# A change to a kernel

A Trainium2 kernel in raw Bass. Each change is traced through the code before it is run; then its result is given, and at the end why.

## The inputs

From the reference program:

~~~python
D_MODEL = 1024
BATCH = 1
SEQ = 256
DEPTH = 2
GRID_W = 64
CTX_LEN = 256
D_SSM = 512
SSM_GROUP = 16
N_SSM_GROUPS = D_SSM // SSM_GROUP
SSM_STATE = 64
D_CONV = 512
CONV_WIDTH = 31
CONV_PAD = CONV_WIDTH // 2
D_MIX = D_SSM + D_CONV
D_IN = D_SSM + 2 * D_CONV
D_FF = 2816
N_EXPERTS = 8
TOP_K = 2
D_FF_EXPERT = 2816
N_MOD = 6
EPS = 1e-6
DT_MIN = 1e-3
DT_MAX = 1e-1
kernel_name = "hybrid_s5_conformer_moe_dit"
~~~

The reference program's inputs, by name, type and shape:

~~~text
x: float32 [1, 256, 1024]
c: float32 [1, 1024]
ctx: float32 [1, 256, 1024]
c_ctx: float32 [1024]
w_ada: float32 [2, 1024, 6144]
b_ada: float32 [2, 6144]
g_pre_mix: float32 [2, 1024]
g_post_mix: float32 [2, 1024]
g_pre_ffn: float32 [2, 1024]
g_post_ffn: float32 [2, 1024]
w_in: float32 [2, 1024, 1536]
ssm_lam_re: float32 [2, 2, 32, 64]
ssm_lam_im: float32 [2, 2, 32, 64]
ssm_log_dt: float32 [2, 2, 32]
ssm_b_re: float32 [2, 2, 32, 64, 16]
ssm_b_im: float32 [2, 2, 32, 64, 16]
ssm_c_re: float32 [2, 2, 32, 16, 64]
ssm_c_im: float32 [2, 2, 32, 16, 64]
ssm_d: float32 [2, 512]
ssm_w_glu: float32 [2, 512, 512]
ssm_b_glu: float32 [2, 512]
conv_w: float32 [2, 31, 512]
conv_b: float32 [2, 512]
conv_ln_g: float32 [2, 512]
conv_ln_b: float32 [2, 512]
w_out: float32 [2, 1024, 1024]
ffn_w_gate: float32 [1, 1024, 2816]
ffn_w_up: float32 [1, 1024, 2816]
ffn_w_down: float32 [1, 2816, 1024]
moe_w_router: float32 [1, 1024, 8]
moe_b_router: float32 [1, 8]
moe_w_gate: float32 [1, 8, 1024, 2816]
moe_w_up: float32 [1, 8, 1024, 2816]
moe_w_down: float32 [1, 8, 2816, 1024]
~~~

## The kernel

This version passes the check below. Parts that the changes do not touch are left out, as marked.

~~~python
from contextlib import ExitStack
import concourse.bass as bass
from concourse import mybir
ALU = mybir.AluOpType
ACT = mybir.ActivationFunctionType
AX_X = mybir.AxisListType.X
F32 = mybir.dt.float32
I32 = mybir.dt.int32
U32 = mybir.dt.uint32
P = 128
HP = 64
TWO_PI = 6.283185307179586
# ... lines 13 to 18 left out
def hybrid_backbone(nc, x, c, ctx_in, c_ctx, w_ada, b_ada, g_pre_mix, g_post_mix, g_pre_ffn, g_post_ffn, w_in,
# ... lines 20 to 22 left out
    _, S, D = x.shape
    T = 2 * S
    L = w_ada.shape[0]
    KC = D // P
    DS = ssm_d.shape[1]
    MC = DS // P
    G, NS, GH = b_re.shape[2:]
    Q = G // 2
    HQ = Q // 2
    CL = P // GH
    NJ = T // CL
    NB = 8
    CW = conv_w.shape[1]
# ... lines 36 to 39 left out
    NE = router_w.shape[2]
    FE = moe_gate.shape[3]
    EPS = 1e-6
    LAT = slice(S, T)
    ALL = slice(0, T)
    assert (S, D, L, DS, G, NS, GH, FN) == (256, 1024, 2, 512, 32, 64, 16, 22) and FE == FF
    with ExitStack() as stack:
        sems = {}
        def sem(name):
            if name not in sems:
                sems[name] = stack.enter_context(nc.semaphore(name))
            return sems[name]
        def sb(name, shape, dt=F32):
            return stack.enter_context(nc.sbuf_tensor(name, shape, dt))
        hT = sb("hT", [P, KC, T])
# ... lines 55 to 60 left out
        ps = stack.enter_context(nc.psum_tensor("ps", [P, 8, 512], F32))
        def view(start, dims, names):
            size = 1
            for d in dims:
                size *= d
            return work[:, start:start + size].rearrange(f"p ({names}) -> p {names}", **dict(zip(names.split(), dims)))
# ... lines 67 to 92 left out
        hid = view(4608, [FN, T], "f t")
        NH = NE // 2
# ... lines 95 to 101 stand in the diff
        hs = view(5376, [2, D], "b f")
# ... lines 103 to 118 stand in the diff
        before = sb("before", [P, P])
        eyeh = sb("eyeh", [P, GH])
# ... lines 121 to 128 left out
        iota_s = aw[:].rearrange("p r l d q b -> p (r l d q b)")[:, 0:NSLOTS]
# ... lines 130 to 140 left out
        norms = sb("norms", [P, 4 * T])
        sq = norms[:, 0:2 * T].rearrange("p (b t) -> p b t", b=2)
# ... lines 143 to 149 stand in the diff
        dg = sb("dg", [P, 4, P])
        wr = sb("wr", [P, KC, NE])
# ... lines 152 to 162 left out
        rank = sb("rank", [P, NE])
        cap = sb("cap", [P, NE])
        slot0 = sb("slot0", [P, NE])
        rel = sb("rel", [P, 2, NE])
# ... lines 167 to 173 left out
        far = sb("far", [P, 2])
        most = sb("most", [P, 1])
# ... lines 176 to 208 left out
        def cols(w, a, b, at=0):
            return at, w.shape[0] // P, b - a, w[:, a:b].rearrange("(k p) n -> p k n", p=P)
        FU = FN // 2
        FH = KC // 2
# ... lines 213 to 227 left out
        steps, used, at = [], [], {}
# ... lines 229 to 283 left out
        def streams(cs):
            return [(1, LAT)] if cs == LAT else [(0, slice(0, S)), (1, LAT)]
        flat_pad = apad[:].rearrange("p m i t -> p (m i t)")[:, 0:2 * D]
# ... lines 287 to 296 stand in the diff
        END = (5, 6, 0, 1)
        assert LAST >= NW
        def big(i):
# ... lines 300 to 305 stand in the diff
            return 2 if big(i) else 1
        def piece(i, j):
# ... lines 308 to 320 stand in the diff
                return [(slice(0, P), 0, 0, 768)]
            return [(slice(0, P), 0, 0, w // 2), (slice(0, TP * (w // 256)), 512, w // 2, 256)]
        NBUF = 12
        gate_end, down_end, up_end, turned = [], [], [], []
        n_blocks = n_parts = 0
        for i in range(NI):
# ... lines 327 to 331 left out
            n_blocks += KC // 2
            up_end.append(n_blocks)
            n_parts += parts(i)
# ... lines 335 to 342 stand in the diff
                b = aT[:].rearrange("p k t -> p (k t)")[:, 2048 * (n - 8):2048 * (n - 8) + 2048]
            else:
                b = norms[:] if n == 10 else Sg.rearrange("p i r s -> p (i r s)")
            return b.rearrange("p (k n) -> p k n", k=2)
        def result(q):
# ... lines 348 to 354 stand in the diff
        def tables_k(queue, l, h, qq):
            n = 4 * l + 2 * h + qq
# ... lines 357 to 370 left out
        def _(sp):
            def load(n):
                if n >= 3:
                    name, count = used[n - 3]
                    sp.wait_ge(sem(name), count)
                if n in grouped:
                    src = by_group(grouped[n][0:DS], 0)
                    for k in range(MC):
                        sp.dma_start(weights(n)[:, k, :], src[k // 2, k % 2]).then_inc(sem(f"ring_in{n % 3}"), 16)
                    if grouped[n].shape[0] > DS:
                        sp.dma_start(weights(n)[:, MC:KC, :], grouped[n][DS:].rearrange("(k p) n -> p k n", p=P))\
                            .then_inc(sem(f"ring_in{n % 3}"), 16)
                    return
                for i, (_, _, _, src) in enumerate(steps[n]):
                    sp.dma_start(weights(n, i), src).then_inc(sem(f"ring_in{n % 3}"), 16)
# ... lines 386 to 397 left out
            sp.dma_start(rows_v[96 + KC:96 + 2 * KC], c[0].rearrange("(c p) -> c p", p=P)).then_inc(r, 16)
            for i, src in enumerate((ctx_in, x)):
                sp.dma_start(xin[:, 2 * i:2 * i + 2, :], src[0].rearrange("(i p) n -> p i n", p=P)).then_inc(sem("x_in"), 16)
# ... lines 401 to 404 left out
            sp.wait_ge(sem("rows_in"), 16 * 13)
            sp.wait_ge(sem("more_rows_in"), 16 * 4)
            for n in range(len(steps)):
# ... lines 408 to 415 left out
                if n == at["down"] + 2:
                    sp.wait_ge(sem("ffn_p"), 14 * FU)
# ... lines 418 to 431 stand in the diff
                    if r not in expert:
                        expert[r] = sp.value_load(by_rank[0:1, r:r + 1], min_val=0, max_val=NE - 1)
                    one = bass.ds(expert[r], 1)
# ... lines 435 to 442 left out
                load_down(n, NI - 1, load, expert)
            def load_down(n, i, load, expert):
# ... lines 445 to 451 stand in the diff
            sp.wait_ge(sem("ranked"), 1)
            experts(0, who_i)
            sp.wait_ge(sem("routed"), 2)
# ... lines 455 to 457 left out
            for q in range(4):
                tt, g = divmod(q, 2)
                sp.wait_ge(sem("rows_out"), q + 1)
                sp.dma_start(out[0, tt * P:(tt + 1) * P, 512 * g:512 * g + 512], result(q)).then_inc(sem("out_done"), 16)
            sp.wait_ge(sem("out_done"), 64)
        @block.gpsimd
        def _(pool):
# ... lines 465 to 470 left out
            pool.memset(ident[:], 0.0).then_inc(n, 1)
# ... lines 472 to 475 left out
            def load_c(l):
                for i, w in enumerate((c_re, c_im)):
                    for q in range(HQ):
                        src = w[l].rearrange("d (f q a) h p -> q a h (d f) p", f=2, a=2)[q]
# ... lines 480 to 502 left out
        def _(act):
# ... lines 504 to 622 left out
            for l in range(L):
# ... lines 624 to 748 left out
                if l == 0:
                    for b in range(2 * FU):
# ... lines 751 to 755 left out
                        if b % 2 == 0:
                            for i, n in enumerate((4, 7)):
                                act.wait_ge(sem("ffn_c"), 7 * b + n)
                                act.activation(sg[:, i, :], sg[:, i, :], ACT.Silu).then_inc(sem("ffn_silu"), 1)
# ... lines 760 to 771 left out
            act.activation(arow.rearrange("p (b n) -> p b n", b=2), ps[:, 6:8, :], ACT.Copy).then_inc(sem("arow_copied"), 1)
            def experts(ph):
                b0, t0, i0, p0 = ph * n_blocks, ph * n_parts, ph * NI, ph * NH
                for k in range(KC):
                    act.wait_ge(sem("gathered"), KC * ph + k + 1)
                    b = 2 * (k % 4)
# ... lines 778 to 789 stand in the diff
                        if i >= 2:
                            act.wait_ge(sem("block_used"), b0 + down_end[i - 2])
                        nt, _, rows, t = piece(i, j)
                        act.activation(hTs[:, i % 2, t:t + nt, 0:rows],
                                       ps[:, 4, 0:P * nt].rearrange("p (t s) -> p t s", t=nt)[:, :, 0:rows],
                                       ACT.Copy).then_inc(sem("h_copied"), 1)
                def copy_y(p):
# ... lines 797 to 808 stand in the diff
                            .then_inc(sem(f"y_ready{g}"), 1)
                def copy_alone():
                    act.wait_ge(sem("block_used"), b0 + down_end[ALONE - 1])
# ... lines 812 to 820 stand in the diff
                        copy_turned(i - 1)
                    act.wait_ge(sem("block_used"), b0 + gate_end[i])
                    for rows, at_, to, n in hidden(i):
# ... lines 824 to 828 left out
                    if i == ALONE:
# ... lines 830 to 838 stand in the diff
            with act.If(over > 0):
                experts(1)
                act.wait_ge(sem("spread"), 2 * SPREADS)
            for tt in range(2):
                a, b = 2 * tt, 2 * tt + 1
                act.wait_ge(sem("spread"), 4 * NH + b + 1)
                act.activation(hs[:, tt, 512:D], ps[:, END[b], :], ACT.Square,
                               scale=D ** -0.5, accum_out=ssq[:, b:b + 1]).then_inc(sem("squared"), 1)
                act.wait_ge(sem("squared"), 3 * tt + 1)
                act.activation(ssq_e[:, tt:tt + 1], ssq[:, b:b + 1], ACT.Identity, bias=eps_t[:, 0:1]).then_inc(sem("squared"), 1)
                act.wait_ge(sem("y_scaled7"), a + 1)
                act.activation(hs[:, tt, 0:512], ps[:, END[a], :], ACT.Square,
                               scale=D ** -0.5, accum_out=ssq[:, a:a + 1]).then_inc(sem("squared"), 1)
                act.wait_ge(sem("squared"), 3 * tt + 3)
                act.activation(rms[:, tt:tt + 1], ssq[:, a:a + 1], ACT.Sqrt, bias=ssq_e[:, tt:tt + 1]).then_inc(sem("rms_ready"), 1)
        @block.tensor
        def _(pe):
            def mm(o, lhs, rhs, start=True, stop=True):
                return pe.matmul(o, lhs, rhs, start=start, stop=stop)
            def turn(o, i, n=P):
                return pe.transpose(o, i, ident[0:n, 0:n])
# ... lines 860 to 1236 left out
            def experts(ph):
                b0, t0, i0, p0 = ph * n_blocks, ph * n_parts, ph * NI, ph * NH
                n = b0
                if ph:
                    pe.wait_ge(sem("spread_added"), SPREADS)
                for k in range(KC):
                    if k >= 4:
                        pe.wait_ge(sem("moved"), MOVED * ph + k - 3)
# ... lines 1245 to 1248 left out
                    for lo, hi in ((0, 512), (512, NSLOTS)):
                        for tt in range(2):
                            if k == 0 and lo == 0:
                                pe.wait_ge(sem("selected"), 2 * ph + tt + 1)
                            last = mm(ps[:, b + lo // 512, 0:hi - lo], ftok[:, tt, P * k:P * k + P], Sel[:, tt, lo:hi], tt == 0, tt == 1)
                    last.then_inc(sem("gathered"), 1)
                def turn_gates():
                    pe.wait_ge(sem("gates_ready"), 2 * (ph + 1))
                    for i in range(4):
# ... lines 1258 to 1268 stand in the diff
                        pe.wait_ge(sem("h_copied"), t0 + turned[i] - parts(i) + j)
                    if i >= 6:
# ... lines 1271 to 1277 stand in the diff
                    def last_slots(n, d):
                        lhs = [xg[:, 2 * d + j, SLOT0[r] + HP:SLOT0[r + 1]] for j in range(2)]
                        for j in range(2):
                            for g in range(w // 256):
                                last = mm(ps[TP * g:TP * g + TP, bank + 1, 0:256], lhs[j],
# ... lines 1283 to 1289 stand in the diff
                        for j in range(2):
                            k = 2 * d + j
                            if heavy(i):
                                lhs = xg[:, k, P * r:P * r + P]
                                mm(ps[:, bank, :], lhs, b[:, j, 0:512], k == 0, k == KC - 1)
                                last = mm(ps[:, bank + 1, 0:w - 512], lhs, b[:, j, 512:w], k == 0, k == KC - 1)
                            elif big(i):
                                for g in range(2):
                                    for t in range(2):
# ... lines 1299 to 1304 stand in the diff
                                    last = mm(ps[HP * g:HP * g + HP, bank, 0:w // 2], lhs,
                                              b[:, j, w // 2 * g:w // 2 * g + w // 2], k == 0, k == KC - 1)
                        if heavy(i) or not big(i):
                            last.then_inc(sem("block_used"), 1)
# ... lines 1309 to 1313 left out
                def project_out(n, i):
                    (r, c), w = items[i], width(i)
                    pe.wait_ge(sem("h_copied"), t0 + turned[i])
                    if c == 0 and p0 + i // 6:
                        for g in range(2):
                            pe.wait_ge(sem(f"y_ready{g}"), 2 * (p0 + i // 6))
                    tiles, blocks = w // P, w // 256
                    def last_slots(n, d):
                        for t in (2 * d, 2 * d + 1):
                            for g in range(4):
                                last = mm(ps[TP * g:TP * g + TP, 6, 0:256], hTs[:, i % 2, 4 + t % 2, TP * (t // 2):TP * (t // 2) + TP],
# ... lines 1325 to 1336 stand in the diff
                                elif big(i):
                                    for e in range(0, HP, TP):
# ... lines 1339 to 1345 stand in the diff
                            last.then_inc(sem("block_used"), 1)
                        else:
# ... lines 1348 to 1350 left out
                def spread(p, q):
                    tt, g = q // 2, q % 2
                    if q < 2:
                        pe.wait_ge(sem(f"y_ready{q}"), 2 * (p0 + p + 1))
# ... lines 1355 to 1390 stand in the diff
                    def turn_last(d):
# ... lines 1392 to 1404 left out
                    if i == 1:
                        pe.wait_ge(sem("moved"), MOVED * (ph + 1))
# ... lines 1407 to 1412 left out
                        pe.wait_ge(sem("h_ready"), i0 + i)
# ... lines 1414 to 1421 stand in the diff
            with pe.If(over > 0):
# ... lines 1423 to 1425 left out
        def _(dve):
            count = [0]
            def link(ins):
                count[0] += 1
                ins.then_inc(sem("dve_chain"), 1)
                dve.wait_ge(sem("dve_chain"), count[0])
# ... lines 1432 to 1437 left out
            tt_, ts_, stt = dve.tensor_tensor, dve.tensor_scalar, dve.scalar_tensor_tensor
# ... lines 1439 to 1443 left out
            swapped, halves = [v.rearrange("x (m a c) -> x m a c", a=2, c=HP) for v in (rows_x, rows_w)]
# ... lines 1445 to 1765 left out
            for l in range(L):
# ... lines 1767 to 1877 left out
                if l == 0:
# ... lines 1879 to 1908 left out
                    for b in range(2 * FU):
# ... lines 1910 to 1916 left out
                        first, second = (hid[:, i, :], hid[:, FU + i, :]) if j else (sg[:, 0, :], sg[:, 1, :])
# ... lines 1918 to 1926 left out
                        if j:
                            dve.wait_ge(sem("ffn_silu"), 2 * i + 1)
                            tt_(first, first, sg[:, 0, :], ALU.mult).then_inc(sem("hid_ready"), 1)
                        combine(b, c22, p5, sum1, after=5)
                        combine(b, c21, product(4), sum1, product_of=4)
                        if j:
                            dve.wait_ge(sem("ffn_silu"), 2 * i + 2)
                            dve.wait_ge(sem("ffn_c"), 7 * b + 7)
                            tt_(second, second, sg[:, 1, :], ALU.mult).then_inc(sem("hid_ready"), 1)
# ... lines 1936 to 1941 left out
                            out_table(1, 0)
# ... lines 1943 to 1949 stand in the diff
            for i in range(2):
# ... lines 1951 to 1963 left out
            tt_(gw[:, :, 0:1], top[:, :, 1:2], top[:, :, 0:1], ALU.subtract).then_inc(sem("top2"), 1)
# ... lines 1965 to 1967 left out
            both = lambda v: v.rearrange("p (i e) -> p i e", i=1).broadcast_to([P, 2, NE])
# ... lines 1969 to 1971 left out
            place = ps[:, 5, 0:2 * NE].rearrange("p (i e) -> p i e", i=2)
            link(stt(key[:], totals, float(NE), iota_s[:, 0:NE], ALU.mult, ALU.subtract))
            link(tt_(above[:], across(key[:]), along(key[:]), ALU.is_gt))
            link(dve.tensor_reduce(rank[:], above[:], AX_X, ALU.add))
            link(tt_(above[:], across(rank[:]), along(iota_s[:, 0:NE]), ALU.is_equal))
            link(tt_(above[:], above[:], across(iota_s[:, 0:NE]), ALU.mult))
# ... lines 1978 to 1991 stand in the diff
                    link(tt_(slot_of[:], rel[:], both(slot0[:]), ALU.add))
                    link(tt_(slot_of[:], slot_of[:], late[:], ALU.add))
                    link(ts_(late[:], rel[:], float(HP + TP), float(SLOT0[NH] - SLOT0[2]), ALU.is_ge, ALU.mult))
# ... lines 1995 to 2003 left out
                for i in range(2):
                    link(ts_(pick, iota_s, mine[:, i, 0:1], None, ALU.is_equal))
# ... lines 2006 to 2034 stand in the diff
            link(dve.reciprocal(gw[:, :, 3:4], gw[:, :, 2:3]))
            link(tt_(gw[:, :, 2:3], gw[:, :, 1:2], gw[:, :, 3:4], ALU.mult))
# ... lines 2037 to 2043 stand in the diff
            def experts(ph):
                b0, i0, p0 = ph * n_blocks, ph * NI, ph * NH
                def copy_y(p):
# ... lines 2047 to 2061 stand in the diff
                for i in range(NI):
                    ended = NH - 1 if i == ALONE else i // 6 - 1 if i % 6 == 0 else -1
# ... lines 2064 to 2069 left out
                    dve.wait_ge(sem("block_used"), b0 + up_end[i])
                    for rows, at_, to, n in hidden(i):
                        o = hs[rows, i % 2, to:to + n]
                        last = tt_(o, o, ps[rows, 2:4, :].rearrange("p b n -> p (b n)")[:, at_:at_ + n], ALU.mult)
                    last.then_inc(sem("h_ready"), 1)
# ... lines 2075 to 2081 stand in the diff
            dve.wait_ge(sem("routed"), 1)
            over = dve.value_load(most_i[0:1, 0:1], min_val=0, max_val=S)
            experts(0)
            with dve.If(over > 0):
                for q in range(4):
                    dve.wait_ge(sem("spread"), 4 * NH + q + 1)
                    dve.tensor_copy(result(q), end_sum(q)).then_inc(sem("spread_added"), 1)
                dve.wait_ge(sem("spread_added"), SPREADS)
                select(1)
                gates(1)
                experts(1)
                dve.wait_ge(sem("spread"), 2 * SPREADS)
            def gained(q):
                dve.wait_ge(sem("spread"), 4 * NH + q + 1)
                if q % 2:
                    dve.wait_ge(sem("squared"), 3 * (q // 2) + 1)
                tt_(quarter_of(last_u[:, q, :]), end_sum(q), quarter_of(arow[:, 512 * (q % 2):512 * (q % 2) + 512]), ALU.mult)\
                    .then_inc(sem("y_scaled7"), 1)
            def root(tt):
                dve.wait_ge(sem("rms_ready"), tt + 1)
                dve.reciprocal(rrms[:, tt:tt + 1], rms[:, tt:tt + 1]).then_inc(sem("rrms_ready"), 1)
            def finish(q):
                tt, g = divmod(q, 2)
                dve.wait_ge(sem("y_scaled7"), q + 1)
                dve.wait_ge(sem("rrms_ready"), tt + 1)
# ... lines 2107 to 2122 left out
def kernel(**inputs):
# ... lines 2124 to 2129 left out
    for name in _INS:
        a = _np.ascontiguousarray(inputs[name])
        arrays[f"in_{name}_dram"] = a
        args.append(nc.dram_tensor(f"in_{name}_dram", a.shape, _mybir.dt.from_np(a.dtype), kind="ExternalInput").ap())
    for i, (shape, dtype) in enumerate(_OUTS):
        dt = _mybir.dt.from_np(_np.dtype(dtype))
        args.append(nc.dram_tensor(f"out_{i}_dram", shape, dt, kind="ExternalOutput").ap())
# ... lines 2137 to 2140 left out
~~~

## The check

Each version is built for the chip and then run in the instruction-level simulator with its race detector on. The run must end, and the outputs must be finite and agree with the reference within bounds. A version can fail by a data race, a semaphore race, a deadlock, NaN or inf, wrong values, a read of memory that it has not written, or a refusal by the build. The simulator fills memory that was never written with NaN and refuses most reads of bytes that still belong to an earlier tile.

## Change 1, to the kernel above

~~~diff
--- before.py
+++ after.py
@@ -95,7 +95,8 @@
         NW = 1
         NM_ = NH - NW
         TP = P // 4
-        SLOTS = [P] * NW + [HP + TP] * NM_ + [HP] * NH
+        TINY = NE - 1
+        SLOTS = [P] * NW + [HP + TP] * NM_ + [HP] * NM_ + [TP]
         SLOT0 = [sum(SLOTS[0:r_]) for r_ in range(NE + 1)]
         NSLOTS = SLOT0[NE]
         xg = view(0, [KC, NSLOTS], "k s")
@@ -103,16 +104,16 @@
         hTs = view(7424, [2, 8, P], "b t s")
         last_u = view(7424, [4, 512], "q n")
         yH = view(9472, [D], "n")
-        yL = view(10496, [512], "n")
-        Gt = view(11008, [NE + NM_, S], "r t")
+        yX = view(10496, [D], "n")
+        yT = view(5120, [256], "n")
+        Gt = view(11520, [NE, S], "r t")
+        GtT = view(13568, [S], "t")
         htok = view(13824, [2, D], "i n")
         arow = view(15872, [D], "n")
         Sg = view(16896, [2, NE, P], "i r s")
         Sel = view(5632, [2, NSLOTS], "i s")
         pick = view(7040, [NSLOTS], "s")
         Sg1 = view(8448, [NE, P], "r s")
-        SgB = view(9728, [2, NM_, P], "i r s")
-        SgB1 = view(10496, [NM_, P], "r s")
         dgA = view(11776, [KC, P], "k s")
         ident = sb("ident", [P, P])
         ones = sb("ones", [P, P])
@@ -143,7 +144,7 @@
         std = norms[:, 2 * T:3 * T]
         rstd = norms[:, 3 * T:4 * T]
         sg = sb("sg", [P, 2, T])
-        yB = sg[:, 0, :]
+        yD = sg[:].rearrange("p b t -> p (b t)")
         gcar = std[:, 0:256].rearrange("p (b d r q) -> p b d r q", d=2, r=2, q=HQ)
         gpre = std[:, 256:512].rearrange("p (d r q b) -> p d r q b", d=2, r=2, q=HQ)
         tS = sg[:, 0, :].rearrange("p (i d r x) -> p i d r x", i=2, d=2, r=2)
@@ -287,10 +288,10 @@
         ftok = flat_pad.rearrange("p (i n) -> p i n", i=2)
         CHUNK = [(0, 1024), (1024, 1024), (2048, 768)]
         NC = len(CHUNK)
-        PAIRS = [1, 0, *range(2, NH)]
-        LAST = PAIRS[-1]
-        items = [(r, c) for p in PAIRS[:-1] for c in range(NC) for r in (p, NH + p)]
-        items += [(r, c) for r in (LAST, NH + LAST) for c in range(NC)]
+        PAIRS = [(1, 4), (0, 6), (2, 5), (3, TINY)]
+        LAST = PAIRS[-1][0]
+        items = [(r, c) for pair in PAIRS[:-1] for c in range(NC) for r in pair]
+        items += [(r, c) for r in PAIRS[-1] for c in range(NC)]
         NI = len(items)
         ALONE = NI - NC
         SPREADS = 4 * NH + 4
@@ -300,6 +301,8 @@
             return items[i][0] < NH
         def heavy(i):
             return items[i][0] < NW
+        def tiny(i):
+            return items[i][0] == TINY
         def width(i):
             return CHUNK[items[i][1]][1]
         def parts(i):
@@ -308,13 +311,23 @@
             w = width(i)
             if heavy(i):
                 return min(4, w // P - 4 * j), 512 * j, P, 4 * j
+            if tiny(i):
+                return 2, 0, TP * (w // 256), 0
             if j:
                 return 2, w // 2, TP * (w // 256), 4
             return w // 256, 0, P, 0
+        def row_pairs(i):
+            return width(i) == 1024 or heavy(i) or tiny(i)
+        def turned_cols(i, c0, t):
+            if row_pairs(i):
+                return slice(c0 + 2 * P * (t // 2) + t % 2, c0 + 2 * P * (t // 2) + 2 * P, 2)
+            return slice(c0 + P * t, c0 + P * t + P)
         def hidden(i):
             w = width(i)
             if heavy(i):
                 return [(slice(0, P), 0, 0, w)]
+            if tiny(i):
+                return [(slice(0, TP * (w // 256)), 0, 0, 256)]
             if not big(i):
                 return [(slice(0, P), 0, 0, w // 2)]
             if w == 1024:
@@ -335,8 +348,18 @@
             turned.append(n_parts)
         n_blocks += width(NI - 1) // 256
         down_end.append(n_blocks)
+        EARLY = NBUF - 1
+        LATE_FROM = 2 * EARLY
+        def home(n):
+            m = n % n_blocks
+            return m % EARLY if m < LATE_FROM else (m - EARLY) % NBUF
+        loads_at = [0] * NBUF
+        landed_at = []
+        for n in range(2 * n_blocks):
+            loads_at[home(n)] += 16
+            landed_at.append(loads_at[home(n)])
         def wblock(n):
-            n %= NBUF
+            n = home(n)
             if n < 8:
                 b = ring[:, 2048 * n:2048 * n + 2048]
             elif n < 10:
@@ -348,7 +371,7 @@
             return hT[:, 2 * q:2 * q + 2, 0:S]
         def quarter_of(v):
             return v.rearrange("p (k t) -> p k t", t=S)
-        MOVED = KC + 5
+        MOVED = KC + 4
         W_BANKS = (2, 3, 4, 0)
         R_BANKS = (0, 1, 2, 3)
         ADA_BANK = {(0, 1): 5, (0, 2): 4, (1, 2): 5}
@@ -418,14 +441,17 @@
                     load_b(1)
             def experts(ph, by_rank):
                 n, expert = ph * n_blocks, {}
-                def load(n, i, src):
-                    if n >= NBUF:
-                        sp.wait_ge(sem("block_used"), n - NBUF + 1)
-                    first = n - ph * n_blocks < NBUF
-                    if first and n % NBUF == NBUF - 1:
-                        sp.wait_ge(sem("gates_turned"), 5 * ph + 4)
-                    sp.dma_start(wblock(n)[:, :, 0:src.shape[2]], src.rearrange("e (k p) n -> p (e k) n", p=P))\
-                        .then_inc(sem(f"block_in{n % NBUF}"), 16)
+                def load(n, i, src, paired=False):
+                    m = n - ph * n_blocks
+                    if m == LATE_FROM:
+                        sp.wait_ge(sem("gates_turned"), 4 * ph + 4)
+                    elif m >= EARLY:
+                        sp.wait_ge(sem("block_used"), n + 1 - (EARLY if m < LATE_FROM else NBUF))
+                    elif ph:
+                        sp.wait_ge(sem("block_used"), n_blocks)
+                    order = "e (p k) n -> p (e k) n" if paired else "e (k p) n -> p (e k) n"
+                    sp.dma_start(wblock(n)[:, :, 0:src.shape[2]], src.rearrange(order, p=P))\
+                        .then_inc(sem(f"block_in{home(n)}"), 16)
                 for i in range(NI):
                     r, c = items[i]
                     f0, w = CHUNK[c]
@@ -445,7 +471,7 @@
                 r, c = items[i]
                 f0, w = CHUNK[c]
                 for d in range(w // 256):
-                    load(n, i, moe_down[0, bass.ds(expert[r], 1), f0 + 256 * d:f0 + 256 * d + 256, :])
+                    load(n, i, moe_down[0, bass.ds(expert[r], 1), f0 + 256 * d:f0 + 256 * d + 256, :], row_pairs(i))
                     n += 1
                 return n
             sp.wait_ge(sem("ftok_turned"), 4)
@@ -778,12 +804,12 @@
                     act.activation(xg[:, k, :], ps[:, b:b + 2, :].rearrange("p b n -> p (b n)")[:, 0:NSLOTS], ACT.Copy)\
                         .then_inc(sem("moved"), 1)
                 for i in range(4):
-                    act.wait_ge(sem("gates_turned"), 5 * ph + i + 1)
+                    act.wait_ge(sem("gates_turned"), 4 * ph + i + 1)
                     act.activation(Gt[:, 4 * (i // 2):4 * (i // 2) + 4, P * (i % 2):P * (i % 2) + P],
                                    ps[:, 4 + i, :].rearrange("p (r s) -> p r s", r=4), ACT.Copy).then_inc(sem("moved"), 1)
-                act.wait_ge(sem("gates_turned"), 5 * ph + 5)
-                act.activation(Gt[:, NE:NE + NM_, :].rearrange("p r (t s) -> p t r s", t=2),
-                               ps[:, 4:6, 0:P * NM_].rearrange("p t (r s) -> p t r s", r=NM_), ACT.Copy).then_inc(sem("moved"), 1)
+                act.wait_ge(sem("moved"), MOVED * ph + MOVED)
+                for q in range(4):
+                    act.activation(GtT[TP * q:TP * q + TP], Gt[P - TP:P, NH, :], ACT.Copy)
                 def copy_turned(i):
                     for j in range(parts(i)):
                         act.wait_ge(sem("h_turned"), t0 + turned[i] - parts(i) + j + 1)
@@ -797,12 +823,13 @@
                     act.wait_ge(sem("block_used"), b0 + down_end[6 * p + 5])
                     if p0 + p:
                         act.wait_ge(sem("spread"), SPREADS * ph + 4 * p)
-                    if PAIRS[p] < NW:
+                    r = PAIRS[p][0]
+                    if r < NW:
                         for g in range(2):
                             act.activation(yH[:, 512 * g:512 * g + 512], ps[:, 5 + g, :], ACT.Copy).then_inc(sem(f"y_ready{g}"), 1)
                         return
                     for q in range(2):
-                        act.activation(yB[TP * q:TP * q + TP, 256 * (q % 2):256 * (q % 2) + 256],
+                        act.activation(yX[TP * (r - NW):TP * (r - NW) + TP, 256 * q:256 * q + 256],
                                        ps[TP * q:TP * q + TP, 6, 0:256], ACT.Copy)
                     for g in range(2):
                         act.activation(yH[HP * g:HP * g + HP, 512 * g:512 * g + 512], ps[HP * g:HP * g + HP, 5, :], ACT.Copy)\
@@ -812,9 +839,9 @@
                     act.wait_ge(sem("spread"), SPREADS * ph + 4 * (NH - 1))
                     for g in range(2):
                         for q in (2 * g, 2 * g + 1):
-                            act.activation(yB[TP * q:TP * q + TP, 256 * (q % 2):256 * (q % 2) + 256],
+                            act.activation(yX[TP * (LAST - NW):TP * (LAST - NW) + TP, 256 * q:256 * q + 256],
                                            ps[TP * q:TP * q + TP, 6, 0:256], ACT.Copy)
-                        act.activation(yH[HP * g:HP * g + HP, 512 * g:512 * g + 512], ps[HP * g:HP * g + HP, 5, :], ACT.Copy)\
+                        act.activation(yD[HP * g:HP * g + HP, 512 * g:512 * g + 512], ps[HP * g:HP * g + HP, 5, :], ACT.Copy)\
                             .then_inc(sem(f"y_ready{g}"), 1)
                 for i in range(NI):
                     if i:
@@ -830,9 +857,8 @@
                         copy_alone()
                 copy_turned(NI - 1)
                 act.activation(root_tick[:], eps_t[:], ACT.Sqrt)
-                act.wait_ge(sem("spread"), SPREADS * ph + 4 * NH)
                 act.wait_ge(sem("block_used"), b0 + n_blocks)
-                act.activation(yH[0:HP, 512:D], ps[0:HP, 7, :], ACT.Copy).then_inc(sem("y_ready1"), 1)
+                act.activation(yT[0:HP], ps[0:HP, 7, 0:256], ACT.Copy).then_inc(sem("y_ready0"), 1)
             experts(0)
             act.wait_ge(sem("routed"), 1)
             over = act.value_load(most_i[0:1, 0:1], min_val=0, max_val=S)
@@ -1258,11 +1284,6 @@
                         for j in range(4):
                             last = turn(ps[:, 4 + i, P * j:P * j + P], Sg[:, i % 2, 4 * (i // 2) + j, :])
                         last.then_inc(sem("gates_turned"), 1)
-                    pe.wait_ge(sem("moved"), MOVED * ph + KC + 2)
-                    for i in range(2):
-                        for j in range(NM_):
-                            last = turn(ps[:, 4 + i, P * j:P * j + P], SgB[:, i, j, :])
-                    last.then_inc(sem("gates_turned"), 1)
                 def turn_h(i, j):
                     pe.wait_ge(sem("h_ready"), i0 + i + 1)
                     if t0 + turned[i] - parts(i) + j:
@@ -1271,7 +1292,7 @@
                         pe.wait_ge(sem("spread_added"), SPREADS * ph + (4 * NH if i >= ALONE else 4 * (i // 6)))
                     nt, c0, rows, _ = piece(i, j)
                     for t in range(nt):
-                        last = turn(ps[:, 4, P * t:P * t + rows], hs[0:rows, i % 2, c0 + P * t:c0 + P * t + P], rows)
+                        last = turn(ps[:, 4, P * t:P * t + rows], hs[0:rows, i % 2, turned_cols(i, c0, t)], rows)
                     last.then_inc(sem("h_turned"), 1)
                 def project_in(n, i, bank, between):
                     r, w = items[i][0], width(i)
@@ -1283,7 +1304,7 @@
                                           wblock(n)[:, j, 256 * g:256 * g + 256], d + j == 0, 2 * d + j == KC - 1)
                         last.then_inc(sem("block_used"), 1)
                     for d in range(KC // 2):
-                        pe.wait_ge(sem(f"block_in{n % NBUF}"), 16 * (n // NBUF + 1))
+                        pe.wait_ge(sem(f"block_in{home(n)}"), landed_at[n])
                         if i == 0 and bank == 0:
                             pe.wait_ge(sem("moved"), MOVED * ph + max(5, 2 * d + 2))
                         b = wblock(n)
@@ -1299,6 +1320,11 @@
                                         mm(ps[HP * g + TP * t:HP * g + TP * t + TP, bank, 0:w // 2],
                                            xg[:, k, SLOT0[r] + TP * t:SLOT0[r] + TP * t + TP],
                                            b[:, j, w // 2 * g:w // 2 * g + w // 2], k == 0, k == KC - 1)
+                            elif tiny(i):
+                                lhs = xg[:, k, SLOT0[r]:SLOT0[r + 1]]
+                                for g in range(w // 256):
+                                    last = mm(ps[TP * g:TP * g + TP, bank, 0:256], lhs,
+                                              b[:, j, 256 * g:256 * g + 256], k == 0, k == KC - 1)
                             else:
                                 lhs = xg[:, k, SLOT0[r]:SLOT0[r] + HP]
                                 for g in range(2):
@@ -1325,12 +1351,17 @@
                                           wblock(n)[:, t % 2, 256 * g:256 * g + 256], c == 0 and t == 0, c == NC - 1 and t == tiles - 1)
                         last.then_inc(sem("block_used"), 1)
                     for d in range(blocks):
-                        pe.wait_ge(sem(f"block_in{n % NBUF}"), 16 * (n // NBUF + 1))
+                        pe.wait_ge(sem(f"block_in{home(n)}"), landed_at[n])
                         b = wblock(n)
                         for j in range(2):
                             t = 2 * d + j
                             first, end = c == 0 and t == 0, c == NC - 1 and t == tiles - 1
                             h, u = divmod(t, blocks)
+                            if tiny(i):
+                                for g in range(4):
+                                    last = mm(ps[TP * g:TP * g + TP, 7, 0:256], hTs[:, i % 2, j, TP * d:TP * d + TP],
+                                              b[:, j, 256 * g:256 * g + 256], first, end)
+                                continue
                             for g in range(2):
                                 if heavy(i):
                                     last = mm(ps[:, 5 + g, :], hTs[:, i % 2, t, :], b[:, j, 512 * g:512 * g + 512], first, end)
@@ -1339,7 +1370,7 @@
                                         mm(ps[HP * g + e:HP * g + e + TP, 5, :], hTs[:, i % 2, u, HP * h + e:HP * h + e + TP],
                                            b[:, j, 512 * g:512 * g + 512], first, end)
                                 else:
-                                    at_ = HP * (1 - g if r >= NH + NW else g)
+                                    at_ = HP * (1 - g)
                                     last = mm(ps[at_:at_ + HP, 7, :], hTs[:, i % 2, u, HP * h:HP * h + HP],
                                               b[:, j, 512 * g:512 * g + 512], first, end)
                         if heavy(i) or not big(i):
@@ -1355,36 +1386,35 @@
                     if q:
                         pe.wait_ge(sem("spread_added"), SPREADS * ph + 4 * p + q)
                     o = ps[:, 4, :]
-                    tok, half = slice(P * tt, P * tt + P), slice(HP * g, HP * g + HP)
-                    r = PAIRS[p]
-                    if r < NW:
-                        mm(o, Gt[:, r, tok], yH[:, 512 * g:512 * g + 512], True, False)
-                        mm(o, Gt[half, NH + r, tok], yL[half, :], False, True).then_inc(sem("spread"), 1)
-                        return
-                    mm(o, Gt[:, NH * g + r, tok], yH[:, 512 * g:512 * g + 512], True, False)
-                    mm(o, Gt[half, NE + r - NW, tok], yB[half, :], False, True).then_inc(sem("spread"), 1)
+                    r = PAIRS[p][0]
+                    mm(o, Gt[:, NH * g + r if r >= NW else r, P * tt:P * tt + P], yH[:, 512 * g:512 * g + 512])\
+                        .then_inc(sem("spread"), 1)
                 def spread_alone(q):
                     tt, g = q // 2, q % 2
                     if q < 2:
                         pe.wait_ge(sem(f"y_ready{g}"), 2 * (p0 + NH) - 1)
                     if q:
                         pe.wait_ge(sem("spread_added"), SPREADS * ph + 4 * (NH - 1) + q)
-                    tok, half = slice(P * tt, P * tt + P), slice(HP * g, HP * g + HP)
-                    mm(ps[:, 4, :], Gt[half, NH * g + LAST, tok], yH[half, 512 * g:512 * g + 512], True, False)
-                    mm(ps[:, 4, :], Gt[half, NE + LAST - NW, tok], yB[half, :], False, True).then_inc(sem("spread"), 1)
+                    tok, half = slice(P * tt, P * tt + P), slice(512 * g, 512 * g + 512)
+                    mm(ps[:, 4, :], Gt[:, NH * g + LAST, tok], yD[:, half], True, False)
+                    mm(ps[:, 4, :], Gt[:, NH, tok], yX[:, half], False, True).then_inc(sem("spread"), 1)
                 def carry(q):
                     if q == 0:
                         pe.wait_ge(sem("spread_added"), SPREADS * ph + 4 * NH)
                     if q == 2:
                         pe.wait_ge(sem("silu_done"), i0 + NI)
                     mm(quarter_of(ps[:, END[q], :]), ident[:], result(q), True, False)
-                def spread_end(q):
-                    tt, g = q // 2, q % 2
-                    if q < 2:
+                def spread_end():
+                    for g in range(2):
                         pe.wait_ge(sem(f"y_ready{g}"), 2 * (p0 + NH))
-                    tok, other = slice(P * tt, P * tt + P), slice(HP * (1 - g), HP * (1 - g) + HP)
-                    mm(ps[:, END[q], :], Gt[other, NH * g + LAST, tok], yH[other, 512 * g:512 * g + 512], False, True)\
-                        .then_inc(sem("spread"), 1)
+                    for turn_ in range(2):
+                        for q in range(4):
+                            tt, g = q // 2, q % 2
+                            quarter = 2 * g + (turn_ + tt) % 2
+                            rows, at_ = slice(TP * quarter, TP * quarter + TP), 256 * (quarter % 2)
+                            last = mm(ps[:, END[q], at_:at_ + 256], GtT[rows, P * tt:P * tt + P], yT[rows, :], False, tt == 1)
+                            if turn_:
+                                last.then_inc(sem("spread"), 1)
                 for i in range(NI):
                     if i0 + i:
                         pe.wait_ge(sem("silu_done"), i0 + i)
@@ -1414,8 +1444,7 @@
                     n = project_in(n, i, 2, spread_last)
                 turn_h(NI - 1, 0)
                 project_out(n, NI - 1)
-                for q in range(4):
-                    spread_end(q)
+                spread_end()
             experts(0)
             pe.wait_ge(sem("routed"), 1)
             over = pe.value_load(most_i[0:1, 0:1], min_val=0, max_val=S)
@@ -1943,7 +1972,7 @@
                     copy_y(3, lambda k, cs: aT[:, k, cs], tables)
                     add_back(3, lambda k, cs: aT[:, k, cs])
                     dve.wait_ge(sem("h_ready3"), KC)
-            dve.memset(yB, 0.0).then_inc(sem("spread_zeroed"), 1)
+            dve.memset(yX[P - TP:P, :], 0.0).then_inc(sem("spread_zeroed"), 1)
             dve.memset(hT[:, :, 0:S], 0.0).then_inc(sem("spread_zeroed"), 1)
             dve.wait_ge(sem("logits"), 1)
             link(dve.tensor_copy(lg[:], ps[:, 4:6, 0:NE]))
@@ -1978,14 +2007,15 @@
             link(dve.tensor_reduce(who[:], above[:], AX_X, ALU.add))
             dve.tensor_copy(who_i[:], who[:]).then_inc(sem("ranked"), 1)
             dve.wait_ge(sem("ranked"), 1)
-            link(ts_(cap[:], rank[:], float(NH), float(TP), ALU.is_lt, ALU.mult))
-            link(ts_(slot0[:], rank[:], float(NW), float(TP), ALU.is_lt, ALU.mult))
-            link(tt_(cap[:], cap[:], slot0[:], ALU.add))
+            link(ts_(cap[:], rank[:], float(TINY), None, ALU.is_lt))
+            link(stt(cap[:], rank[:], float(NH), cap[:], ALU.is_lt, ALU.add))
+            link(stt(cap[:], rank[:], float(NW), cap[:], ALU.is_lt, ALU.add))
+            link(ts_(cap[:], cap[:], float(TP), float(TP), ALU.mult, ALU.add))
             link(ts_(slot0[:], rank[:], float(NH), float(TP), ALU.min, ALU.mult))
             link(stt(slot0[:], rank[:], float(HP), slot0[:], ALU.mult, ALU.add))
             link(ts_(late[:, 0], rank[:], float(NW), float(TP), ALU.min, ALU.mult))
             link(tt_(slot0[:], slot0[:], late[:, 0], ALU.add))
-            link(stt(rel[:], place, -float(HP), both(cap[:]), ALU.add, ALU.subtract))
+            link(tt_(rel[:], place, both(cap[:]), ALU.subtract))
             def select(ph):
                 if ph:
                     link(ts_(late[:], rel[:], 0.0, UNROUTED, ALU.is_lt, ALU.mult))
@@ -2006,29 +2036,27 @@
                     stt(Sel[:, i, :], iota_s, mine[:, i, 1:2], pick, ALU.is_equal, ALU.add).then_inc(sem("selected"), 1)
                     dve.wait_ge(sem("selected"), 2 * ph + i + 1)
             def gates(ph):
-                light = iota_s[:, SLOT0[NH]:].rearrange("p (r d s) -> p r d s", r=NH, d=1)
+                light = iota_s[:, SLOT0[NH]:SLOT0[TINY]].rearrange("p (r s) -> p r s", r=NM_)
                 mid = iota_s[:, SLOT0[NW]:SLOT0[NH]].rearrange("p (r s) -> p r s", r=NM_)
-                mid_b = mid[:, :, HP:].rearrange("p r (d s) -> p r d s", d=1).broadcast_to([P, NM_, 4, TP])
                 for i in range(2):
-                    for j, o, b in ((0, Sg[:, i], SgB[:, i]), (1, Sg1, SgB1)):
+                    for j, o in ((0, Sg[:, i]), (1, Sg1)):
                         w = gw[:, i, 3 - j:4 - j]
                         halves = o.rearrange("p r (d s) -> p r d s", d=2)
                         for to, slots in ((o[:, 0:NW].rearrange("p r s -> p (r s)"), iota_s[:, 0:SLOT0[NW]]),
-                                          (halves[:, NH:NH + NW], light[:, 0:NW].broadcast_to([P, NW, 2, HP])),
                                           (halves[:, NW:NH, 0], mid[:, :, 0:HP]),
                                           (halves[:, NH + NW:NE, 1], mid[:, :, 0:HP]),
-                                          (halves[:, NW:NH, 1], light[:, NW:NH, 0]),
-                                          (halves[:, NH + NW:NE, 0], light[:, NW:NH, 0]),
-                                          (b.rearrange("p r (d s) -> p r d s", d=4), mid_b)):
+                                          (halves[:, NW:NH, 1], light),
+                                          (halves[:, NH + NW:NE, 0], light),
+                                          (o[:, NH, 0:P - TP].rearrange("p (r s) -> p r s", r=NM_), mid[:, :, HP:]),
+                                          (o[:, NH, P - TP:P], iota_s[:, SLOT0[TINY]:NSLOTS])):
                             ts_(to, slots, mine[:, i, j:j + 1], w, ALU.is_equal, ALU.mult).then_inc(sem("gate_part"), 1)
                     dve.wait_ge(sem("gate_part"), 28 * ph + 14 * i + 14)
-                    tt_(Sg[:, i], Sg[:, i], Sg1, ALU.add)
-                    tt_(SgB[:, i], SgB[:, i], SgB1, ALU.add).then_inc(sem("gates_ready"), 1)
+                    tt_(Sg[:, i], Sg[:, i], Sg1, ALU.add).then_inc(sem("gates_ready"), 1)
                     dve.wait_ge(sem("gates_ready"), 2 * ph + i + 1)
             select(0)
             link(tt_(key[:], totals, cap[:], ALU.subtract))
             link(dve.tensor_reduce(most[:], key[:], AX_X, ALU.max))
-            link(ts_(most[:], most[:], -float(HP), 0.0, ALU.add, ALU.max))
+            link(ts_(most[:], most[:], 0.0, None, ALU.max))
             dve.tensor_copy(most_i[:], most[:]).then_inc(sem("routed"), 1)
             dve.wait_ge(sem("gate_exp"), 1)
             link(ts_(gw[:, :, 2:3], gw[:, :, 1:2], 1.0, None, ALU.add))
@@ -2037,7 +2065,7 @@
             gates(0)
             link(tt_(key[:], key[:], cap[:], ALU.subtract))
             link(dve.tensor_reduce(far[:, 0:1], key[:], AX_X, ALU.max))
-            link(ts_(far[:, 0:1], far[:, 0:1], float(2 * HP), None, ALU.is_gt))
+            link(ts_(far[:, 0:1], far[:, 0:1], 0.0, None, ALU.is_gt))
             link(tt_(far[:, 1:2], who[:, 1:2], who[:, NH:NH + 1], ALU.subtract))
             link(stt(who[:, NH:NH + 1], far[:, 1:2], far[:, 0:1], who[:, NH:NH + 1], ALU.mult, ALU.add))
             dve.tensor_copy(who2_i[:], who[:]).then_inc(sem("routed"), 1)
@@ -2047,15 +2075,13 @@
                     dve.wait_ge(sem("block_used"), b0 + down_end[6 * p + 5])
                     if p0 + p:
                         dve.wait_ge(sem("spread"), SPREADS * ph + 4 * p)
-                    if PAIRS[p] < NW:
-                        for g in range(2):
-                            dve.tensor_copy(yL[HP * g:HP * g + HP, :], ps[HP * g:HP * g + HP, 7, :]).then_inc(sem(f"y_ready{g}"), 1)
-                        return
-                    dve.tensor_copy(yH[HP:P, 0:512], ps[HP:P, 7, :]).then_inc(sem("y_ready0"), 1)
-                    for q in range(2, 4):
-                        dve.tensor_copy(yB[TP * q:TP * q + TP, 256 * (q % 2):256 * (q % 2) + 256],
+                    r = PAIRS[p][0]
+                    to = yH if r >= NW else yD
+                    dve.tensor_copy(to[HP:P, 0:512], ps[HP:P, 7, :]).then_inc(sem("y_ready0"), 1)
+                    for q in range(2, 4) if r >= NW else ():
+                        dve.tensor_copy(yX[TP * (r - NW):TP * (r - NW) + TP, 256 * q:256 * q + 256],
                                         ps[TP * q:TP * q + TP, 6, 0:256])
-                    dve.tensor_copy(yH[0:HP, 512:D], ps[0:HP, 7, :]).then_inc(sem("y_ready1"), 1)
+                    dve.tensor_copy(to[0:HP, 512:D], ps[0:HP, 7, :]).then_inc(sem("y_ready1"), 1)
                 def add(p, q):
                     dve.wait_ge(sem("spread"), SPREADS * ph + 4 * p + q + 1)
                     tt_(result(q), result(q), quarter_of(ps[:, 4, :]), ALU.add).then_inc(sem("spread_added"), 1)
@@ -2075,7 +2101,7 @@
                     if ended >= 0:
                         add(ended, 3)
                 dve.wait_ge(sem("block_used"), b0 + n_blocks)
-                dve.tensor_copy(yH[HP:P, 0:512], ps[HP:P, 7, :]).then_inc(sem("y_ready0"), 1)
+                dve.tensor_copy(yT[HP:P], ps[HP:P, 7, 0:256]).then_inc(sem("y_ready1"), 1)
             def end_sum(q):
                 return quarter_of(ps[:, END[q], :])
             dve.wait_ge(sem("spread_zeroed"), 2)
~~~

### Trace

1. Hunks in order.
 - Slots: `SLOTS` gets a last slot of `TP`; `TINY` = 7.
 - Views: `yX`, `yT`, `Gt`, `GtT` replace `yL`, `yB`, `SgB`, `SgB1`; `yD` is all of `sg`.
 - Pairing: `PAIRS` becomes tuples; `tiny`, `row_pairs`, `turned_cols` added to `piece` and `hidden`.
 - Weight ring: `home`, `landed_at`, `EARLY`, `LATE_FROM`; `MOVED` = KC+4.
 - SP: `load` waits change; down weights may load as `(p k)`.
 - ACT: `gates_turned` by 4, `GtT` copies, y copies to `yX`, `yD`, `yT`; one `spread` wait goes.
 - PE: SgB transposes go; tiny matmuls in banks 0, 2, 7; spreads rewritten; `spread_end` uses 32-row operands.
 - DVE: a `yX` memset, `cap`, `rel`, `gates`, `most`, `far`, y copies.

2. Space in `work`. SLOTS = 128, 96×3, 64×3, 32, so SLOT0 = 0,128,224,320,416,480,544,608,640. `xg` is 0..5120, `yT` 5120..5376, `hs` 5376..7424, `hTs` 7424..9472, `yH` 9472..10496, `yX` 10496..11520, `Gt` 11520..13568, `GtT` 13568..13824, `htok` from 13824. The live expert buffers do not overlap. `Sel` ends at 6912 and `pick` at 7680, both inside hs/hTs, used before those in each phase.

3. Do `cap` and slot0 match SLOTS? The three compares sum to 3, 2, 1, 0 for ranks 0, 1–3, 4–6, 7; times 32 plus 32 gives 128, 96, 64, 32. slot0 at rank 1 is 32+64+32 = 128, rank 4 is 128+256+32 = 416, rank 7 is 608. The old `rel` subtracted HP separately; `cap` now includes it, so `most` and `far` lose HP consistently (total − 2·cap > 0). Rank 7 holds at most 512/8 = 64 = 2·32, so two phases suffice. The inner part of `select` is left out, but `rel` keeps its meaning.

4. `gates`: seven writes per j, 14 per i, against `28 * ph + 14 * i + 14`. Shapes: mid [P,3,96], light 416:608 as [P,3,64], `o[:, NH, 0:96]` as [3,32], and 32 slots for tiny. Rows 0, 1–3 and 5–7 (both halves) and row 4 are all written. `gates_ready` moves to the remaining add, two per phase. Nothing is left unwritten.

5. Does the gate layout meet the y layout? Row 1 has rank 1 low and rank 4 high; row 5 is swapped. `yH` for pair (1,4): ACT puts ps bank 5 at [0:64, 0:512] and [64:128, 512:]; DVE puts bank 7 at [64:128, 0:512] and [0:64, 512:]. `at_ = HP * (1 - g)` agrees. Row 2 holds 2/5. Row 3 holds 3/6, yet 6 pairs with 0: DVE sends it to `yD`, since `to = yH if r >= NW else yD`, and `copy_alone` fills the opposite quarters of `yD` from rank 3. `spread_alone` uses rows 3 and 7 with `yD`. This agrees.

6. Is `yX` complete before `spread_alone`? Rows 0:32 come from pair 0, 32:64 from pair 2, and 64:96 from `copy_alone` with q = 0..3. Rows 96:128 come from the memset. ACT writes q 0,1 before its `y_ready`; DVE writes q 2,3 before its `y_ready1`, and the g = 1 matmul reads those columns. Input and output start in different quadrants with one tensor input each; the two-input VectorE hazard does not apply. Whether an older view in the left-out lines still uses columns 10496..11520 when the memset runs is not visible.

7. `y_ready` counts. Each of three pairs gives 2 per g: 6. `copy_alone` gives 7, the tail ACT `y_ready0` and DVE `y_ready1` give 8. Waits are 2(p+1), 7, 8. Could the DVE tail stand in for the seventh `y_ready1`? It waits for `b0 + n_blocks`, the last project_out; the call site of `spread_alone` is only partly shown, though `spread_last` runs inside each item's second project_in. The removed ACT wait on `spread` guarded `yH`; the tail writes `yT` now, whose earlier reader is a phase behind.

8. Ring. m = 0..10 use homes 0..10; 11..21 repeat them, waiting n+1−11; m = 22 is home 11 (Sg) and waits `gates_turned` 4; m = 23 is home 0, last used by m = 11, and waits n+1−12 = 12 blocks. m = 33 is home 10 after 21; m = 34 is home 11 after 22. All waits name the predecessor. Phase 1 begins with `block_used >= n_blocks`. `landed_at` counts per home in issue order, and no two loads of one home are in flight together. `turn_gates` needs far fewer than 22 blocks, so no cycle appears.

9. Paired rows. The down block with `(p k)` has row 2p+j. `turned_cols` takes 256·(t//2)+t%2 in steps of 2: 128 columns. Width 1024: t = 4h+u, so d = 2h+u//2, j = u%2, matching f = 512h+256(u//2)+2p+u%2. Width 768 outside heavy and tiny has three tiles per half and stays unpaired. Last slots at 1024: columns 512+t, f = 256g+2p+t, read with d = g. Heavy at 768, j = 1: c0 = 512, two tiles. Tiny: two tiles, rows 32·blocks, read as `hTs[:, i % 2, j, TP * d:TP * d + TP]`. All consistent.

10. Tiny in PSUM. Gate/up lie at quadrants g, 256 columns; `hidden` gives rows 0:128 or 0:96. The output is bank 7, quadrant g, start at c = 0, t = 0. By the Trainium skill's PSUM page a start clears one bank over the written quadrants only, so the four g groups do not clear each other. `y_ready >= 6` guards bank 7 at i = 21. The tail reads are ACT on 0:64 and DVE on 64:128, different quadrants.

11. `moved`: 8 + 4 = 12 = MOVED. The GtT copies follow on ACT after the self wait, and PE reads GtT only after `y_ready0` = 8, an ACT increment issued later on its strict FIFO. The four copies replicate row NH's slots 96:128, the tiny gates.

12. `spread_end`: the order is q0 quarter 0 bank 5, q1 quarter 2 bank 6, q2 quarter 1 bank 0, q3 quarter 3 bank 1, then quarters 1, 3, 0, 2. Could two row tiles hit one bank together? Row tile 1 reaches bank 5 only after q2 on the same row tile, which started after q0 and is equally long. Starts 0/32/64/96 are legal tile positions by the TensorE page. Columns 256·(quarter%2) match `yT`'s quarters. `spread` rises by 4, in q order, to 20.

13. The stop argument is `tt == 1`, not the second turn: banks 5 and 6 never get a stop, banks 0 and 1 get two. Does it change sums? The PSUM page says `last_mm` behaves as 0x0 and a synchronised read mid-group is allowed; the carry's start set the bits over all 512 columns. Values hold; only a checker that tracks stops could object, and none is shown.

14. Weighing: no certain fault was found. The riskiest new access is PE reading `yX` rows 96:128, closed by `dve.memset(yX[P - TP:P, :], 0.0)`, subject to unseen older views of those columns; the odd stop flag comes second. The forecast is a pass.

Verdict before the run: it passes the check (chance of passing: 77 in 100).

### Result

The version failed with a data race.

~~~text
PsumBankConflict: PSUM bank conflict (core 0): PE WRITE(ps) and the earlier PE WRITE(ps) both use PSUM bank 5, partitions 0-31, and nothing orders them: the earlier instruction is PE instruction #5574 and engine PE is only synchronized with PE instructions through #5573. PSUM collision: two Tensor Engine matmuls from different row tiles (stationary operands at SBUF partitions 0 and 32, tiling mode 32x128) write the same PSUM bank quadrant (partitions 0-127 and 0-127) without ordering. The PE array runs different row tiles of one tiling mode concurrently; on trn2 this is NRT error 1004 (PSUM_COLLISION) at 4 or more fp32 columns per matmul and silently wrong sums at 1-2 columns.
Prior Instruction I-11654 :  PE Matmult wait:S[y_ready1]>=8 out=[dt.float32@ps_set+2560:[[4096, 128], [1, 256]]] in=[dt.float32@work_set+5120:[[18944, 32], [1, 256]], dt.float32@work_set+13568:[[18944, 32], [1, 128]]] start_tensor_calc=False stop_tensor_calc=False tile_size=(32, 128) tile_position=(0, 0) 
Current Instruction I-11658 :  PE Matmult out=[dt.float32@ps_set+2816:[[4096, 128], [1, 256]]] in=[dt.float32@work_set+611328:[[18944, 32], [1, 256]], dt.float32@work_set+619776:[[18944, 32], [1, 128]]] start_tensor_calc=False stop_tensor_calc=False tile_size=(32, 128) tile_position=(32, 0)  update:S[spread]++1
~~~

## Trying a fix

The message names two PE writes of bank 5: I-11654 at ps+2560, columns 0:256, from SBUF partition 0, and I-11658 at ps+2816, columns 256:512, from partition 32. They are q = 0 of `spread_end`: quarter 0 in turn 0 and quarter 1 in turn 1. Both cover all 128 output partitions, and `turn_` brings no wait. Step 12 took queue order and equal length for ordering, but row tiles run concurrently. The change's 32-row `rows` set this off; banks 6, 0 and 1 repeat it with quarters 2/3, 1/0 and 3/2. In this layout a completion wait or an explicit drain must separate the turns. One wait before turn 1 covers all four banks and keeps the first four matmuls free to overlap. No other printed matmul contracts over separate 32-row tiles.

~~~diff
--- before.py
+++ after.py
@@ -1409,4 +1409,6 @@
                         pe.wait_ge(sem(f"y_ready{g}"), 2 * (p0 + NH))
                     for turn_ in range(2):
+                        if turn_:
+                            pe.wait_ge(sem("half_spread"), 4 * (ph + 1))
                         for q in range(4):
                             tt, g = q // 2, q % 2
@@ -1414,6 +1416,5 @@
                             rows, at_ = slice(TP * quarter, TP * quarter + TP), 256 * (quarter % 2)
                             last = mm(ps[:, END[q], at_:at_ + 256], GtT[rows, P * tt:P * tt + P], yT[rows, :], False, tt == 1)
-                            if turn_:
-                                last.then_inc(sem("spread"), 1)
+                            last.then_inc(sem("spread" if turn_ else "half_spread"), 1)
                 for i in range(NI):
                     if i0 + i:
~~~

Each turn-0 matmul raises `half_spread` on completion, so the wait for 4, or 8 in phase 1, orders every bank's first row tile before its second. `spread` still rises only in turn 1, four times. The wait depends only on earlier PE work, so it cannot deadlock. The new semaphore needs one free slot and an unused name, both likely. A hidden fault remains possible: `tt == 1` as the stop argument, or a left-out view overlapping `yX`. A pass is the likelier outcome. Chance of passing: 80 in 100.

The patched version stopped with an error in the simulator.

~~~text
RuntimeError: I-11661: start=False matmul into ps outside an open accumulation group in that PSUM bank (none started, already stopped, or the data belongs to another group): missing start=True?
~~~

### A second try, on top of the first

The conflict on bank 5 no longer shows; the run now stops at a fault that the race hid, step 13's stop flag. `carry` opens one group per bank over all 512 columns, and `spread_end` adds to it twice. With `tt == 1` as the stop argument, turn 0 already stops q = 2 in bank 0 and q = 3 in bank 1, so their turn-1 matmuls, with start False, find the group closed. Turn 0 was I-11654 to I-11657; if the new wait takes one number, I-11661 is q = 2 of turn 1. The same argument leaves banks 5 and 6, where `tt` is 0, unstopped before their readers. The stop has to come at each bank's last matmul, in turn 1: `turn_ == 1` mends all four.

~~~diff
--- before.py
+++ after.py
@@ -1415,5 +1415,5 @@
                             quarter = 2 * g + (turn_ + tt) % 2
                             rows, at_ = slice(TP * quarter, TP * quarter + TP), 256 * (quarter % 2)
-                            last = mm(ps[:, END[q], at_:at_ + 256], GtT[rows, P * tt:P * tt + P], yT[rows, :], False, tt == 1)
+                            last = mm(ps[:, END[q], at_:at_ + 256], GtT[rows, P * tt:P * tt + P], yT[rows, :], False, turn_ == 1)
                             last.then_inc(sem("spread" if turn_ else "half_spread"), 1)
                 for i in range(NI):
~~~

Each bank now gets one start from `carry`, one open addition in turn 0 and one stopping addition in turn 1, after the semaphore wait. The turn-0 stop in bank 0 or 1 closed the group for the other column half, so the stop appears to act on the whole bank, and the turn-1 stop should close both halves. Counts do not change. A later reader or wrong values could still fail, but the traced layouts agree. Chance of passing: 86 in 100.

The patched version passed the check.

The patch cures the race: the wait on `half_spread` orders each bank's two row tiles, and moving the stop satisfies the group check. The pass confirms both together; the stop change alone was not run, nor was the patched version run on a chip. The change's layout stays. Given up is overlap between the turns: each second matmul waits for all four first ones, where a wait per q would order less.

## Why change 1 failed

The deciding rule is on the Trainium skill's PSUM page: different row tiles may not write one PSUM bank at the same time, and software has to order them. Disjoint columns do not help. Before the change, the last `spread` matmuls gave each bank `END[q]` one matmul after `carry`, from a single 64-row half, with stop set.

The second run adds a rule of the simulator's group check: a matmul with start False that it checks needs an open accumulation group in its bank, so the stop belongs on the group's last matmul. That same single stopping matmul kept the old code within this rule. By the PSUM page the stop flag has no observable effect on hardware, so this second fault is one of the check.

On a chip. A chip is exposed to the same hazard: the page measured error 1004 for such writes at four or more columns, and these have 256. Whether this exact pair would overlap in time is not run.

The trace in hindsight. Step 12 went wrong. It asked the right question, "Could two row tiles hit one bank together?", then closed it with "Row tile 1 reaches bank 5 only after q2 on the same row tile, which started after q0 and is equally long."

That is an argument from issue order and assumed durations, with no wait behind it. The TensorE page's in-order starts and ends come from traces, and the checker does not accept them as an order between row tiles. Step 12 had already listed the evidence: bank 5 gets quarter 0 in the first turn and quarter 1 in the second.

Step 13 saw the odd stop flag and was right that `last_mm` does not change the sums. It went wrong in setting aside a checker that tracks stops because "none is shown". The first message was silent on the flag because the race ended the run first; the second run refused it. Step 14 then forecast a pass on both errors: it ranked the `yX` rows as the riskiest new access, put the stop flag second, and did not list the row tiles at all.

To carry over. When a change splits a contraction over several row tiles, list the row tiles that write each PSUM bank quadrant. Two different ones of one tiling mode need a completion wait or an explicit drain between them, or a layout with one row tile per bank quadrant; disjoint columns and estimated matmul times do not count. When one matmul of a group becomes two, put the stop on the group's last.
